# Transformer forward pass: mixer heads, memory attention, feed-forward, gMLP and latent attention

A Trainium2 kernel in Tile, and a series of changes to it. Each change is traced through the code, then its result is given.

The kernel takes 512 tokens of 1024 features through fox and sb attention heads, memory attention, a convolutional feed-forward block, a gMLP, two MLPs and a latent attention layer; fp32 operands are split into high and low F32R parts that `mm3` multiplies in three matmuls. `weave` merges Python generators by nominal times and so fixes the code order; `manual_schedule` keeps PE and SP in that order, the other engines take ready work, and Tile's semaphores enforce the dependences that the code order implies. PSUM is shared out as three "f", two "s", two "t" and one "o" bank. The pools' slots nearly fill the 208 KiB per partition that the Trainium skill (SBUF — State Buffer) leaves usable: fourteen "s8" tiles in `mlp` (eight of hT, four of xT, two of x) take 112, two slots of seven `p_t2` tags 28, four "wh"/"wl" pairs 32, three "ch"/"cl" pairs 12, two "pp" 10, two "wst" 8 and six 512-byte constants 3, together 205. A fifth "wh"/"wl" pair would add 8 and a third `p_t2` slot 14, so "wh" has exactly four slots and "kp" exactly two.

## The inputs

The reference program's inputs, by name, type and shape:

~~~text
x: float32 [1, 512, 1024]
mem: float32 [1, 256, 1024]
attn_norm_g: float32 [1, 1024]
w_in: float32 [1, 1024, 3080]
b_forget: float32 [1, 8]
fox_out_g: float32 [1, 512]
sb_out_g: float32 [1, 512]
w_out: float32 [1, 1024, 1024]
xattn_norm_g: float32 [1, 1024]
mem_norm_g: float32 [1, 1024]
w_mq: float32 [1, 1024, 1024]
w_mkv: float32 [1, 1024, 2048]
w_mo: float32 [1, 1024, 1024]
ffn_norm_g: float32 [1, 1024]
w_up: float32 [1, 1024, 5632]
conv_w: float32 [1, 3, 5632]
conv_b: float32 [1, 5632]
w_down: float32 [1, 2816, 1024]
final_norm_g: float32 [1024]
positions_2: int32 [1, 512]
norm_mix_g_2: float32 [2, 1024]
norm_mlp_g_2: float32 [2, 1024]
a_w_in_2: float32 [1, 1024, 4096]
a_ln_v_g_2: float32 [1, 2048]
a_ln_v_b_2: float32 [1, 2048]
a_w_s_2: float32 [1, 8, 128, 128]
a_b_s_2: float32 [1, 8, 128]
a_w_out_2: float32 [1, 2048, 1024]
b_w_q_a_2: float32 [1, 1024, 384]
b_q_norm_g_2: float32 [1, 384]
b_w_q_b_2: float32 [1, 384, 1536]
b_w_o_2: float32 [1, 1024, 1024]
kv_src_norm_g_2: float32 [1024]
kv_w_a_2: float32 [1024, 320]
kv_a_norm_g_2: float32 [256]
kv_w_b_2: float32 [256, 2048]
mlp_w1_2: float32 [2, 1024, 4096]
mlp_w2_2: float32 [2, 4096, 1024]
final_norm_g_2: float32 [1024]
~~~

## The kernel

This version passes the check below. Parts that the changes do not touch are left out, as marked.

~~~python
import heapq
import itertools
import math
from contextlib import ExitStack
import numpy as np
import concourse.bass as bass
import concourse.tile as tile
from concourse import mybir
from concourse._compat import with_exitstack
F32 = mybir.dt.float32
F32R = mybir.dt.float32r
BF16 = mybir.dt.bfloat16
I32 = mybir.dt.int32
AF = mybir.ActivationFunctionType
ALU = mybir.AluOpType
AX = mybir.AxisListType
PSUM = bass.MemoryType.PSUM
DRAM = bass.MemoryType.DRAM
P = 128
T = 512
NB = 4
D = 1024
EPS = 1e-6
BIG = 1e30
D_FF = 2816
GATE = 2048
MAGIC = 12582912.0
BANKS = {"f": 3, "s": 2, "t": 2, "o": 1}
# ... lines 29 to 37 left out
class Pair:
    def __init__(self, his, los, per):
        self.his, self.los, self.per = his, los, per
    def extend(self, other):
        self.his += other.his
        self.los += other.los
    def at(self, k):
        i, j = divmod(k, self.per)
        return self.his[i][:, j], self.los[i][:, j]
def weave(*lanes):
    heap = [(t0 + 0.5 * (t1 - t0) / n, i, 0) for i, (t0, t1, n, _) in enumerate(lanes)]
    heapq.heapify(heap)
    while heap:
        t, i, k = heapq.heappop(heap)
        t0, t1, n, gen = lanes[i]
        if next(gen, None) is not None:
            heapq.heappush(heap, (t0 + (k + 1.5) * (t1 - t0) / n, i, k + 1))
def run(gen):
    for _ in gen:
        pass
class Kernel:
    def __init__(self, ctx, tc, a, out):
        self.tc, self.nc, self.a, self.out = tc, tc.nc, a, out
        pool = lambda name, bufs, **kw: ctx.enter_context(tc.tile_pool(name=name, bufs=bufs, **kw))
# ... lines 62 to 71 left out
    def s8(self, shape, dt=F32):
        return self.p_s8.tile(shape, dt, tag="s8", name="s8")
    def t2(self, tag, shape=(P, T), dt=F32):
        return self.p_t2.tile(list(shape), dt, tag=tag, name=tag)
    def pp(self, n=1280):
        return self.p_pp.tile([P, n], F32, tag="pp", name="pp")
    def sm(self, n):
        return self.p_sm.tile([P, n], F32, tag=f"sm{n}", name="sm")
    def ps(self, tag):
        return self.p_ps.tile([P, T], F32, tag=tag, name="ps_" + tag, bufs=BANKS[tag])
    def bank(self, m):
        return self.ps("fffsstto"[m])
    def xc(self, m):
        return self.x[m // 4][:, m % 4]
    def split(self, hi, lo, src, scale=None):
        nc = self.nc
        if scale is None:
            nc.scalar.copy(hi, src)
            nc.vector.tensor_sub(lo, src, hi.bitcast(F32))
        else:
            nc.scalar.activation(hi, src, AF.Copy, scale=scale)
            nc.vector.scalar_tensor_tensor(lo, src, scale, hi.bitcast(F32), op0=ALU.mult, op1=ALU.subtract)
    def weights(self, src, shape, gain=None):
        k, n = shape
        st = self.p_wst.tile([P, k, n], F32, tag="wst", name="wst")
        self.nc.sync.dma_start(st, src)
        h = self.p_w.tile([P, k, n], F32R, tag="wh", name="wh")
        l = self.p_w.tile([P, k, n], F32R, tag="wl", name="wl")
# ... lines 100 to 104 left out
        return h, l
    def w_cols(self, w, c0, n=128):
        return self.w_rows(w, 0, w.shape[0] // P, c0, n)
    def w_rows(self, w, r0, nk, c0, n, gain=None):
        return self.weights(w[r0:r0 + nk * P, c0:c0 + n].rearrange("(k p) n -> p k n", p=P), (nk, n), gain)
    def mm3(self, out, a, b, first, last):
        mm = self.nc.tensor.matmul
        (ah, al), (bh, bl) = a, b
        mm(out, lhsT=ah, rhs=bh, start=first, stop=False)
        mm(out, lhsT=ah, rhs=bl, start=False, stop=False)
        mm(out, lhsT=al, rhs=bh, start=False, stop=last)
    def tform(self, ps, w, x, nk, cols=slice(0, T)):
        h, l = w
        for k in range(nk):
            xh, xl = x.at(k)
            self.mm3(ps[:, cols], (h[:, k], l[:, k]), (xh[:, cols], xl[:, cols]), k == 0, k == nk - 1)
            self.tick()
            yield 1
    def tokens(self, ps, units, per, x, nk, blocks):
        for k in range(nk):
            for b in blocks:
                xh, xl = x.at(k)
                h, l = units[k // per]
                cols = slice(b * P, (b + 1) * P)
                n = h.shape[-1]
                self.mm3(ps[b][:, 0:n], (xh[:, cols], xl[:, cols]), (h[:, k % per], l[:, k % per]), k == 0, k == nk - 1)
                self.tick()
                yield 1
    def tick(self):
        self.steps += 1
        while self.later and self.later[0][0] <= self.steps:
            self.later.pop(0)[1]()
        if not self.later:
            self.flush()
    def flush(self):
        todo, self.waiting = self.waiting, []
        for f in todo:
            f()
    def when_normed(self, f):
        if self.later:
            self.waiting.append(f)
        else:
            f()
    def new_T(self, nk=8, width=T):
        per = min(nk, 2048 // width)
        n = -(-nk // per)
        his = [self.s8([P, per, width], F32R) for _ in range(n)]
        los = [self.s8([P, per, width], F32R) for _ in range(n)]
        return Pair(his, los, per)
    def split_chunk(self, src):
        h = self.p_c.tile([P, T], F32R, tag="ch", name="ch")
        l = self.p_c.tile([P, T], F32R, tag="cl", name="cl")
        self.split(h, l, src)
        return h, l
    def down(self, act, w, nk, evac, tail=3, groups=(range(8),)):
        for ms in groups:
            n = len(ms)
            ps = {m: self.bank(m) for m in ms}
            per = min(2, 8 // n)
            units = {}
            def operands(k):
                if k % per == 0:
                    units[0] = self.w_rows(w, k * P, per, ms[0] * P, n * P)
                h, l = units[0]
                return act(k), (h[:, k % per], l[:, k % per])
            def step(k, m, ak, wk):
                s = slice((m - ms[0]) * P, (m - ms[0] + 1) * P)
                self.mm3(ps[m], (wk[0][:, s], wk[1][:, s]), ak, k == 0, k == nk - 1)
            for k in range(nk - tail):
                ak, wk = operands(k)
                for m in sorted(ms, key=lambda m: (m < 3, m)):
                    step(k, m, ak, wk)
                    yield 1
            ops = [(k, *operands(k)) for k in range(nk - tail, nk)]
            for m in ms:
                for k, ak, wk in ops:
                    step(k, m, ak, wk)
                    yield 1
                evac(m, ps[m])
    def gain_rows(self, tag, g, n=T):
        t = self.t2(tag, [P, n])
        self.nc.sync.dma_start(t, g.partition_broadcast(P))
        return t
    def rstd_from(self, ms, n=1):
        r = self.sm(n)
        self.nc.gpsimd.tensor_tensor(r, ms, self.m_half[:, 0:n], op=ALU.pow)
        return r
    def rstd(self, srcs, n, spares, scale=1.0):
        nc = self.nc
        ss = self.sm(2)
        for h, (src, sp) in enumerate(zip(srcs, spares)):
            nc.scalar.activation(sp, src, AF.Square, scale=scale, accum_out=ss[:, h:h + 1])
        ms = self.sm(1)
        nc.vector.tensor_scalar(ms, ss[:, 0:1], 1.0 / n, EPS, op0=ALU.mult, op1=ALU.add)
        if len(srcs) == 2:
            nc.vector.scalar_tensor_tensor(ms, ss[:, 1:2], 1.0 / n, ms, op0=ALU.mult, op1=ALU.add)
        return self.rstd_from(ms)
# ... lines 202 to 209 left out
    def mean_sq(self, acc, n, eps=EPS, bank="o"):
# ... lines 211 to 216 left out
        return ms
    def spread(self, col, bank="o"):
        nc = self.nc
        nb = col.shape[1]
        d = self.t2("sq", [P, nb, P])
        nc.vector.tensor_tensor(d, self.ident.unsqueeze(1).to_broadcast([P, nb, P]),
                                col.unsqueeze(2).to_broadcast([P, nb, P]), op=ALU.mult)
        ps = self.ps(bank)
        nc.tensor.matmul(ps[:, 0:nb * P], lhsT=self.ones, rhs=d.rearrange("p b t -> p (b t)"), start=True, stop=True)
        r = self.t2("row")
        nc.scalar.copy(r[:, 0:nb * P], ps[:, 0:nb * P])
        return r
    def boundary(self, g, rows=True):
        nc = self.nc
        xT, acc = self.new_T(), self.t2("acc")
        def evac(m, ps):
            xm = self.xc(m)
            nc.vector.tensor_add(xm, ps, xm)
            self.split(*xT.at(m), xm, scale=None if g is None else g[:, m:m + 1])
            self.squares(acc, xm, m == 0, m == 7)
            if m == 7:
                self.norm = n = {"xT": xT}
                def col():
                    n["col"] = self.rstd_from(self.mean_sq(acc, D), NB)
                def row():
                    n["row"] = self.spread(n["col"])
                self.later = [(self.steps + 5, col)] + [(self.steps + 11, row)] * rows
        return evac
    def probs_T(self, probs, j, causal=True):
# ... lines 246 to 250 left out
        h = self.p_c.tile([P, T], F32R, tag="ch", name="ch")
        l = self.p_c.tile([P, T], F32R, tag="cl", name="cl")
        self.split(h[:, s], l[:, s], pt[:, s])
        return s, h[:, s], l[:, s]
    def attend(self, rows, nj, causal, products):
        prev = None
        for j in range(nj):
# ... lines 258 to 265 left out
    def prob_rows(self):
        p = self.pp()
        return [p[:, 64 * i * (i + 1):64 * i * (i + 1) + P * (i + 1)] for i in range(NB)]
    def consts(self):
        a, nc, c = self.a, self.nc, self.const
        self.ident = c.tile([P, P], F32, name="ident")
# ... lines 272 to 274 left out
        self.ones = c.tile([P, P], F32, name="ones")
        nc.vector.memset(self.ones, 1.0)
        self.m_half = c.tile([P, 4], F32, name="m_half")
        nc.vector.memset(self.m_half, -0.5)
        self.causal = c.tile([P, P], F32, name="causal")
# ... lines 280 to 282 left out
        self.chunk = c.tile([P, P], F32, name="chunk")
        nc.vector.memset(self.chunk, 0.0)
        nc.vector.memset(self.chunk[0:64, 64:128], -BIG)
    def columns(self, name, rows):
# ... lines 287 to 295 left out
        t = self.const.tile([P, n], F32, name=name)
        nc.vector.tensor_copy(t, ps[:, 0:n])
        return t
    def run(self):
        a, nc = self.a, self.nc
        self.steps, self.later, self.waiting = 0, [], []
        self.begin()
        self.mixers()
        self.memory()
        self.ffn()
        self.gmlp()
        self.mlp(0)
        self.mla()
        self.mlp(1)
    def begin(self):
        a, nc = self.a, self.nc
        vec = lambda v: v.rearrange("(c p) -> c p", p=P)
        st = [self.s8([P, 2, D]) for _ in range(2)]
        xs = [st[b // 2][:, b % 2] for b in range(NB)]
        load = lambda b: nc.sync.dma_start(xs[b], a["x"][0, b * P:(b + 1) * P, :])
        load(0)
        self.consts()
        g = self.columns("g_attn", [vec(a["attn_norm_g"][0])])
        load(1)
        self.x = [self.s8([P, 4, T]) for _ in range(2)]
        xT = self.new_T()
        col = self.const.tile([P, NB], F32, name="col0")
        n = self.norm = {"xT": xT, "col": col}
        v = [self.s8([P, NB, 4, 2, 64], F32R) for _ in range(2)]
        values = None
        for b in range(NB):
            self.ingest(b, xs[b], g, xT, self.x)
            col_b = self.block_rstd(xs[b])
            nc.vector.tensor_copy(col[:, b:b + 1], col_b)
            if values is None:
                values = self.vproj(v, 1024)
            if b:
                run(next(values))
            if b + 2 < NB:
                load(b + 2)
        run(next(values))
        n["row"] = self.spread(col)
        self.x_dram = self.p_d.tile([2, P, 4 * T], F32, name="x_dram")
        for h in range(2):
            nc.scalar.dma_start(self.x_dram[h], self.x[h].rearrange("p k t -> p (k t)"))
        names = [("fox", a["fox_out_g"][0]), ("sb", a["sb_out_g"][0]), ("mem", a["mem_norm_g"][0]),
                 ("xattn", a["xattn_norm_g"][0]), ("ffn", a["ffn_norm_g"][0]), ("final", a["final_norm_g"]),
                 ("mix0", a["norm_mix_g_2"][0]), ("mlp0", a["norm_mlp_g_2"][0]), ("mix1", a["norm_mix_g_2"][1]),
                 ("kv", a["kv_src_norm_g_2"]), ("mlp1", a["norm_mlp_g_2"][1])]
        g = self.columns("gains", [vec(v) for _, v in names])
        self.g, i = {}, 0
        for nm, w in names:
            k = w.shape[0] // P
            self.g[nm] = g[:, i:i + k]
            i += k
        self.v_fox = v
    def ingest(self, b, xb, g, xT, keep=None):
        nc = self.nc
        cols = slice(b * P, (b + 1) * P)
        for h in range(2):
            ps = self.ps("f" if keep is None else "st"[h])
            for j in range(4):
                m = 4 * h + j
                nc.tensor.transpose(ps[:, j * P:(j + 1) * P], xb[:, m * P:(m + 1) * P], self.ident)
            pv = ps.rearrange("p (k t) -> p k t", k=4)
            xg = self.t2("f", [P, 4, P])
            nc.vector.tensor_tensor(xg, pv, g[:, 4 * h:4 * h + 4].unsqueeze(2).to_broadcast([P, 4, P]), op=ALU.mult)
            i, k = divmod(4 * h, xT.per)
            self.split(xT.his[i][:, k:k + 4, cols], xT.los[i][:, k:k + 4, cols], xg)
            if keep is not None:
                nc.scalar.copy(keep[h][:, :, cols], pv)
    def block_rstd(self, xb):
        return self.rstd([xb[:, 0:512], xb[:, 512:1024]], D, [self.t2("sq") for _ in range(2)])
    def vproj(self, v, c0):
        w, n = self.a["w_in"][0], self.norm
        units = [self.w_rows(w, 2 * u * P, 2, c0, 512) for u in range(4)]
        def block(b):
            ps = {b: self.ps("f")}
            yield from self.tokens(ps, units, 2, n["xT"], 8, [b])
            for h in range(2):
                src = ps[b][:, 256 * h:256 * h + 256].rearrange("p (h d) -> p h d", h=4)
                self.split(v[h][:, b, :, 0], v[h][:, b, :, 1], src, scale=n["col"][:, b:b + 1])
        for b in range(NB):
            yield block(b)
    def forget(self):
        a, nc, n = self.a, self.nc, self.norm
        w = a["w_in"][0]
        st = self.p_wst.tile([P, 8, P], F32, tag="wst", name="wst")
        nc.gpsimd.memset(st, 0.0)
        nc.sync.dma_start(st[:, :, 0:8], w[:, 3072:3080].rearrange("(k p) n -> p k n", p=P))
        h = self.p_w.tile([P, 8, P], F32R, tag="wh", name="wh")
        l = self.p_w.tile([P, 8, P], F32R, tag="wl", name="wl")
        self.split(h, l, st)
        ps = self.ps("f")
        run(self.tform(ps, (h, l), n["xT"], 8))
        bf = self.const.tile([8, 1], F32, name="bf")
        nc.sync.dma_start(bf, a["b_forget"][0].rearrange("(h o) -> h o", o=1))
        u, e = self.t2("kp"), self.t2("ex")
        nc.vector.tensor_mul(u[0:8], ps[0:8], n["row"][0:8])
        nc.vector.tensor_scalar(u[0:8], u[0:8], bf, None, op0=ALU.add)
        nc.vector.tensor_scalar(e[0:8], u[0:8], -1.0, None, op0=ALU.mult)
        nc.vector.tensor_tensor(e[0:8], u[0:8], e[0:8], op=ALU.min)
        nc.scalar.activation(e[0:8], e[0:8], AF.Exp)
        nc.scalar.activation(e[0:8], e[0:8], AF.Ln, bias=1.0)
        nc.vector.scalar_tensor_tensor(u[0:8], u[0:8], 0.0, e[0:8], op0=ALU.min, op1=ALU.subtract)
        c = self.t2("kp")
        nc.vector.tensor_tensor_scan(c[0:8], self.ones[0:8, 0:1].to_broadcast([8, T]), u[0:8], 0.0,
                                     op0=ALU.mult, op1=ALU.add)
        nc.vector.tensor_scalar(c[0:8], c[0:8], -8.0, None, op0=ALU.mult)
        d = self.p_d.tile([8, T], F32, name="cdram")
        nc.scalar.dma_start(d, c[0:8])
        return d
    def qk_pair(self, pr):
        nc, n = self.nc, self.norm
        q0 = pr * P if pr < 4 else 1536 + (pr - 4) * P
        ws = [self.w_cols(self.a["w_in"][0], c) for c in (q0, q0 + 512)]
        t = self.s8([P, 4, T], F32R)
        ql = self.t2("ql", dt=F32R)
        for which in range(2):
            ps, f = self.ps("f"), self.t2("f")
            yield from self.tform(ps, ws[which], n["xT"], 8)
            nc.vector.tensor_mul(f, ps, n["row"])
            for e in range(2):
                s, o = slice(64 * e, 64 * e + 64), slice(64 - 64 * e, 128 - 64 * e)
                nc.scalar.copy(t[s, 2 * which + e], f[s])
                if which == 0:
                    nc.scalar.copy(t[o, e], f[s])
                    nc.vector.tensor_sub(ql[s], f[s], t[s, e].bitcast(F32))
                else:
                    nc.vector.tensor_sub(t[o, 2 + e], f[s], t[s, 2 + e].bitcast(F32))
        self.qk[pr] = t, ql
    def scores(self, ps, qk, e, i):
        mm = self.nc.tensor.matmul
        t, ql = qk
        n, s = (i + 1) * P, slice(64 * e, 64 * e + 64)
        cols = slice(i * P, (i + 1) * P)
        mm(ps[:, :n], lhsT=t[:, e, cols], rhs=t[:, 2 + e, :n], start=True, stop=False)
        mm(ps[:, :n], lhsT=ql[s, cols], rhs=t[s, 2 + e, :n], start=False, stop=True)
    def fox_head(self, hd, cd):
        nc, e = self.nc, hd % 2
        cb, cm = self.t2("kp"), self.t2("ex")
        nc.scalar.dma_start(cb, cd[hd].partition_broadcast(P))
        nc.gpsimd.tensor_add(cm.rearrange("p (i k) -> p i k", i=NB), cb.rearrange("p (i k) -> p i k", i=NB),
                             self.causal.unsqueeze(1).to_broadcast([P, NB, P]))
        self.rows[hd] = rows = self.prob_rows()
        for i, p in enumerate(rows):
            ps = self.ps("s")
            self.scores(ps, self.qk[hd // 2], e, i)
            m, n, init = self.sm(1), i * P, -3.0e38
            if i:
                m0 = self.sm(1)
                nc.vector.tensor_tensor_reduce(out=p[:, :n], in0=ps[:, :n], in1=cb[:, :n], scale=1.0, scalar=init,
                                               op0=ALU.add, op1=ALU.max, accum_out=m0)
                init = m0
            s = slice(n, n + P)
            nc.vector.tensor_tensor_reduce(out=p[:, s], in0=ps[:, s], in1=cm[:, s], scale=1.0, scalar=init,
                                           op0=ALU.add, op1=ALU.max, accum_out=m)
            nm, rs, r = self.sm(1), self.sm(1), self.sm(1)
            nc.vector.tensor_scalar(nm, m, -0.125, None, op0=ALU.mult)
            nc.scalar.activation(p, p, AF.Exp, bias=nm, scale=0.125, accum_out=rs)
            nc.vector.reciprocal(r, rs)
            nc.vector.tensor_scalar(p, p, r, None, op0=ALU.mult)
            yield 1
    def sb_head(self, hd):
        nc, e = self.nc, hd % 2
        self.rows[8 + hd] = rows = self.prob_rows()
        for i, sg in enumerate(rows):
            n = (i + 1) * P
            ps = self.ps("s")
# ... lines 465 to 476 left out
    def mix_head(self, hd, v, mixed, acc):
        nc, mm = self.nc, self.nc.tensor.matmul
        pr, e = hd % 8 // 2, hd % 2
        po = self.ps("o")
        def products(j, part):
            s, h, l = part
            vw = v[hd % 8 // 4][:, j, hd % 4].rearrange("p x d -> p (x d)")
            mm(po[:, s], lhsT=vw, rhs=h, start=j == 0, stop=False)
            mm(po[:, s], lhsT=vw, rhs=l, start=False, stop=j == NB - 1)
        yield from self.attend(self.rows[hd], NB, True, products)
        s, o = slice(64 * e, 64 * e + 64), slice(64 - 64 * e, 128 - 64 * e)
        nc.scalar.copy(mixed[s, pr], po[o])
        nc.vector.tensor_add(mixed[s, pr], po[s], mixed[s, pr])
        if e == 1:
            self.squares(acc, mixed[:, pr], pr == 0, pr == 3)
    def mixers(self):
        a, nc = self.a, self.nc
        self.qk, self.rows = {}, {}
        cd = self.forget()
        run(self.qk_pair(0))
        mixed = [self.s8([P, 4, T]) for _ in range(2)]
        accs = [self.t2("acc") for _ in range(2)]
        v_sb = [self.s8([P, NB, 4, 2, 64], F32R) for _ in range(2)]
        def fillers():
            yield from self.qk_pair(1)
            yield from self.qk_pair(2)
            for block in self.vproj(v_sb, 2560):
                yield from block
            yield from self.qk_pair(3)
            yield from self.qk_pair(4)
            yield from self.qk_pair(5)
            mem = self.memory_keys()
            yield from itertools.islice(mem, 18)
            yield from self.qk_pair(6)
            yield from itertools.islice(mem, 8)
            yield from self.qk_pair(7)
            yield from mem
            yield from self.memory_values()
        def normed(kind, bank):
            col = self.rstd_from(self.mean_sq(accs[kind], 512, bank=bank), NB)
            yield 1
            row = self.spread(col, bank)
            for pr in range(4):
                m = mixed[kind][:, pr]
                nc.vector.scalar_tensor_tensor(m, m, self.g[("fox", "sb")[kind]][:, pr:pr + 1], row,
                                               op0=ALU.mult, op1=ALU.mult)
            yield 1
        fill = fillers()
        lanes = [(-0.4, 5.5, 80, itertools.islice(fill, 80)), (5.5, 16.8, 132, fill), (9.4, 10.2, 2, normed(0, "f"))]
        for hd in range(16):
            kind = hd // 8
            v = (self.v_fox, v_sb)[kind]
            lanes.append((hd, hd + 0.8, 4, self.fox_head(hd, cd) if kind == 0 else self.sb_head(hd - 8)))
            lanes.append((hd + 1, hd + 2, 8, self.mix_head(hd, v, mixed[kind], accs[kind])))
        weave(*lanes)
        self.x = [self.s8([P, 4, T]) for _ in range(2)]
        for h in range(2):
            nc.scalar.dma_start(self.x[h].rearrange("p k t -> p (k t)"), self.x_dram[h])
        out = self.down(lambda k: self.split_chunk(mixed[k // 4][:, k % 4]), a["w_out"][0], 8,
                        self.boundary(self.g["xattn"]), groups=(range(3), range(3, 8)))
        weave((0, 1, 64, out), (0.04, 0.14, 2, normed(1, "o")))
    def memory_keys(self):
        a, nc = self.a, self.nc
        wkv = a["w_mkv"][0]
        st = self.s8([P, 2, D])
        for b in range(2):
            nc.sync.dma_start(st[:, b], a["mem"][0, b * P:(b + 1) * P, :])
        self.memT = memT = self.new_T(8, 256)
        self.m_col = col = self.const.tile([P, 2], F32, name="m_col")
        for b in range(2):
            self.ingest(b, st[:, b], self.g["mem"], memT)
            nc.vector.tensor_copy(col[:, b:b + 1], self.block_rstd(st[:, b]))
            yield 1
        row = self.spread(col, "f")
        self.mk = Pair([self.s8([P, 8, 256], F32R)], [self.s8([P, 8, 256], F32R)], 8)
        for c in range(8):
            w = self.w_cols(wkv, c * P)
            ps, f = self.ps("f"), self.t2("f")
            for i, _ in enumerate(self.tform(ps, w, memT, 8, slice(0, 256))):
                if i % 2:
                    yield 1
            nc.vector.tensor_mul(f[:, 0:256], ps[:, 0:256], row[:, 0:256])
            self.split(*self.mk.at(c), f[:, 0:256])
    def memory_values(self):
        a, col = self.a, self.m_col
# ... lines 562 to 569 left out
    def memory(self):
# ... lines 571 to 574 left out
        def queries(h):
            ws = [self.w_cols(wq, (2 * h + c) * P) for c in range(2)]
            qs[h] = q = self.s8([P, 4, T], F32R)
            for c in range(2):
                ps = self.ps("f")
                yield from self.tform(ps, ws[c], n["xT"], 8)
                def evac(c=c, ps=ps):
                    f = self.t2("f")
                    nc.vector.tensor_mul(f, ps, n["row"])
                    self.split(q[:, 2 * c], q[:, 2 * c + 1], f)
                self.when_normed(evac)
        def scores(h):
            q = qs[h]
            p = self.pp()
            rows[h] = [p[:, 256 * i:256 * i + 256] for i in range(NB)]
            for i, pi in enumerate(rows[h]):
                ps = self.ps("s")
                cols = slice(i * P, (i + 1) * P)
                for c in range(2):
                    self.mm3(ps[:, 0:256], (q[:, 2 * c, cols], q[:, 2 * c + 1, cols]), self.mk.at(2 * h + c), c == 0, c == 1)
                m, nm, rs, r = (self.sm(1) for _ in range(4))
                nc.vector.reduce_max(m, ps[:, 0:256], axis=AX.X)
                nc.vector.tensor_scalar(nm, m, -0.0625, None, op0=ALU.mult)
                nc.scalar.activation(pi, ps[:, 0:256], AF.Exp, bias=nm, scale=0.0625, accum_out=rs)
                nc.vector.reciprocal(r, rs)
                nc.vector.tensor_scalar(pi, pi, r, None, op0=ALU.mult)
                yield 1
        def outputs(h):
            if h % 2 == 0:
                oT.extend(self.new_T(4))
            parts = [self.probs_T(rows[h], 0, False)]
            yield 1
            parts.append(self.probs_T(rows[h], 1, False))
            yield 1
            for c in range(2):
                po = self.ps("o")
                s = slice(256 * h + P * c, 256 * h + P * c + P)
                for j, (_, ph, pl) in enumerate(parts):
                    self.mm3(po, (self.mv.his[0][:, j, s], self.mv.los[0][:, j, s]), (ph, pl), j == 0, j == 1)
                    yield 1
                self.split(*oT.at(2 * h + c), po)
        out = self.down(oT.at, a["w_mo"][0], 8, self.boundary(self.g["ffn"]), groups=(range(3), range(3, 8)))
        lanes = [(-2, -1, 16, queries(0)), (-1, 0, 16, queries(1)), (0, 1, 16, queries(2)), (1, 2, 16, queries(3)),
                 (2.4, 3.0, 6, itertools.islice(out, 6)), (3.0, 3.4, 6, itertools.islice(out, 6)),
                 (3.4, 4.1, 3, itertools.islice(out, 3))]
        for h in range(4):
            lanes.append((h, h + 0.6, 4, scores(h)))
            lanes.append((h + 0.7, h + 1.3, 6, outputs(h)))
        weave(*lanes)
        run(out)
    def ffn(self):
        a, nc, n = self.a, self.nc, self.norm
        wu, wd = a["w_up"][0], a["w_down"][0]
        vec = lambda v: v.rearrange("(c p) -> c p", p=P)
        w01 = self.columns("w01", [vec(a["conv_w"][0, i]) for i in range(2)])
        w2b = self.columns("w2b", [vec(a["conv_w"][0, 2]), vec(a["conv_b"][0])])
        hT = [self.s8([P, 4, T]) for _ in range(6)]
        held = {}
        def evac(ch, ps):
            u, y = self.t2("f"), self.t2(("kp", "ex")[ch >= 22])
            nc.vector.tensor_mul(u, ps, n["row"])
            nc.scalar.activation(y, u, AF.Identity, bias=w2b[:, 44 + ch:45 + ch], scale=w2b[:, ch:ch + 1])
            for d in (1, 2):
# ... lines 638 to 653 left out
        def evac(m, ps):
            xm, zg = self.xc(m), self.t2("f")
            nc.vector.tensor_add(xm, ps, xm)
            nc.scalar.activation(zg, xm, AF.Copy, scale=g1[:, m:m + 1])
            self.split(*xT.at(m), zg, scale=g2[:, m:m + 1])
            self.squares(acc, xm, m == 0, m == 7)
            self.squares(acc1, zg, m == 0, m == 7)
        run(self.down(lambda k: self.split_chunk(hT[k // 4][:, k % 4]), wd, 22, evac))
        new = self.norm = {"xT": xT}
        r1 = self.const.tile([P, NB], F32, name="r1")
        def cols():
# ... lines 665 to 667 left out
            nc.vector.tensor_mul(ms, ms, r1)
            nc.vector.tensor_scalar(ms, ms, EPS, None, op0=ALU.add)
            new["col"] = self.const.tile([P, NB], F32, name="col1")
            nc.vector.tensor_mul(new["col"], self.rstd_from(ms, NB), r1)
        def residual():
            row = self.spread(r1)
            for m in range(8):
                nc.vector.scalar_tensor_tensor(self.xc(m), self.xc(m), g1[:, m:m + 1], row, op0=ALU.mult, op1=ALU.mult)
        def rows():
            new["row"] = self.spread(new["col"])
        at = self.steps
        self.later = [(at + 7, cols), (at + 16, rows), (at + 26, residual)]
    def mlp(self, i):
        a, nc, n = self.a, self.nc, self.norm
        w1, w2 = a["mlp_w1_2"][i], a["mlp_w2_2"][i]
        hT = [self.s8([P, 4, T]) for _ in range(8)]
        def evac(c, ps):
            t = self.t2("f")
            nc.vector.scalar_tensor_tensor(t, ps, 0.0, n["row"], op0=ALU.max, op1=ALU.mult)
            nc.scalar.activation(hT[c // 4][:, c % 4], t, AF.Square)
        for c in range(32):
            w, ps = self.w_cols(w1, c * P), self.ps("f")
            run(self.tform(ps, w, n["xT"], 8))
            self.when_normed(lambda c=c, ps=ps: evac(c, ps))
        act = lambda k: self.split_chunk(hT[k // 4][:, k % 4])
        if i == 0:
            run(self.down(act, w2, 32, self.boundary(None, rows=False)))
        else:
            self.last_down(act, w2, 32)
    def last_down(self, act, w, nk, tail=3):
        a, nc = self.a, self.nc
        ps = [[self.bank(2 * b + h) for h in range(2)] for b in range(NB)]
        def operands(k):
            h, l = self.w_rows(w, k * P, 1, 0, D)
            return act(k), (h[:, 0], l[:, 0])
        def step(k, b, ak, wk):
            cols = slice(b * P, (b + 1) * P)
            for h in range(2):
                s = slice(h * 512, (h + 1) * 512)
                self.mm3(ps[b][h], (ak[0][:, cols], ak[1][:, cols]), (wk[0][:, s], wk[1][:, s]), k == 0, k == nk - 1)
        for k in range(nk - tail):
            ak, wk = operands(k)
            for b in (2, 3, 0, 1):
                step(k, b, ak, wk)
                if k == 4:
                    for m in range(8):
                        nc.tensor.matmul(ps[b][m // 4][:, (m % 4) * P:(m % 4 + 1) * P], lhsT=self.xc(m)[:, b * P:(b + 1) * P],
                                         rhs=self.ident, start=False, stop=False)
        ops = [(k, *operands(k)) for k in range(nk - tail, nk)]
        g = [self.gain_rows("ql", a["final_norm_g_2"][512 * h:512 * h + 512]) for h in range(2)]
        for b in range(NB):
            for k, ak, wk in ops:
                step(k, b, ak, wk)
            os_ = [self.t2(t) for t in ("kp", "ex")]
            r = self.rstd(ps[b], D, os_)
            for h, o in enumerate(os_):
                nc.vector.scalar_tensor_tensor(o, ps[b][h], r, g[h], op0=ALU.mult, op1=ALU.mult)
                nc.sync.dma_start(self.out[0, b * P:(b + 1) * P, 512 * h:512 * h + 512], o)
    def gmlp(self):
        a, nc, n = self.a, self.nc, self.norm
        w = a["a_w_in_2"][0]
        v = [self.s8([P, GATE]) for _ in range(NB)]
        stats = self.const.tile([P, NB, 4, 6], F32, name="stats")
        for q in range(4):
            ps = [self.bank(4 * (q % 2) + b) for b in range(NB)]
            units = [self.w_rows(w, 2 * u * P, 2, GATE + 512 * q, 512) for u in range(4)]
            run(self.tokens(ps, units, 2, n["xT"], 8, range(NB)))
            for b in range(NB):
                vs = v[b][:, 512 * q:512 * q + 512]
                nc.scalar.activation(vs, ps[b], AF.Gelu, scale=n["col"][:, b:b + 1])
                nc.vector.bn_stats(stats[:, b, q], vs)
        wsp = [self.t2(t, [P, 2, 2, P], F32R) for t in ("kp", "kp", "ex", "ex")]
        bs = [self.t2("ql", [P, 4, P]) for _ in range(2)]
        sums = [self.t2("acc", [P, 4, P]) for _ in range(2)]
        def spatial_weights(q):
            st = self.pp(512).rearrange("p (g j) -> p g j", g=4)
            nc.sync.dma_start(st, a["a_w_s_2"][0, 4 * q:4 * q + 4].rearrange("g i j -> i g j"))
            ps = self.ps("t")
            for g in range(4):
                nc.vector.memset(st[0:64, g, 64:128], 0.0)
                nc.tensor.transpose(ps[:, g * P:(g + 1) * P], st[:, g], self.ident)
            wT = self.t2("sq")
            nc.scalar.copy(wT, ps)
            for g2 in range(2):
                t = wsp[2 * q + g2]
                self.split(t[:, :, 0], t[:, :, 1], wT[:, 256 * g2:256 * g2 + 256].rearrange("p (g i) -> p g i", g=2))
            ps = self.ps("t")
            nc.tensor.matmul(ps, lhsT=self.ones, rhs=wT, start=True, stop=True)
            nc.scalar.copy(sums[q].rearrange("p g i -> p (g i)"), ps)
            nc.sync.dma_start(bs[q].rearrange("p g i -> p (g i)"),
                              a["a_b_s_2"][0, 4 * q:4 * q + 4].rearrange("g i -> (g i)").partition_broadcast(P))
        vec = lambda x: x.rearrange("(c p) -> c p", p=P)
        ln = self.columns("ln", [vec(a["a_ln_v_g_2"][0]), vec(a["a_ln_v_b_2"][0])])
        for b in range(NB):
            mv, ms, nmr = self.sm(2), self.sm(1), self.sm(1)
            nc.vector.bn_aggr(mv, stats[:, b])
            nc.vector.tensor_scalar(ms, mv[:, 1:2], EPS, None, op0=ALU.add)
            r = self.rstd_from(ms)
            nc.vector.scalar_tensor_tensor(nmr, mv[:, 0:1], -1.0, r, op0=ALU.mult, op1=ALU.mult)
# ... lines 767 to 773 left out
        def gate(c):
            w_c, ps, t = self.w_cols(w, c * P), self.ps("f"), self.t2("f")
            yield from self.tform(ps, w_c, n["xT"], 8)
            nc.vector.tensor_mul(t, ps, n["row"])
            nc.scalar.activation(uT[c // 4][:, c % 4], t, AF.Gelu)
        def spatial(c):
            g = c // 2
            h = self.p_c.tile([P, NB, P], F32R, tag="ch", name="ch")
            l = self.p_c.tile([P, NB, P], F32R, tag="cl", name="cl")
# ... lines 783 to 820 left out
    def rope_tables(self):
        a, nc, v = self.a, self.nc, self.nc.vector
        pi = self.const.tile([P, NB], I32, name="pos_i")
        nc.sync.dma_start(pi, a["positions_2"][0].rearrange("(b p) -> p b", p=P))
        inv = self.const.tile([P, 32], F32, name="inv")
        nc.sync.dma_start(inv, a["inv_freq"].partition_broadcast(P))
        pos = self.const.tile([P, NB], F32, name="pos")
# ... lines 828 to 834 left out
        for name, turn in (("cos", 0.25), ("sin", 0.0)):
# ... lines 836 to 849 left out
            t = self.const.tile([P, NB, 32], F32, name=name)
# ... lines 851 to 861 left out
    def mla(self):
# ... lines 863 to 905 left out
        kv, ops, rows = {}, {}, {}
        def values(pr):
            u = self.w_rows(wkv, 0, 2, 512 * pr, 512)
            v = self.s8([P, NB, 2, 256], F32R)
# ... lines 910 to 931 left out
        def queries(hd):
            qk = ops[hd][0]
            wq = self.weights(wqb[:, :, hd, 0:128], (3, 128))
            t = self.t2("f")
            for b in range(NB):
                nc.gpsimd.tensor_copy(t[:, b * P:(b + 1) * P].rearrange("p (o d) -> p o d", o=2),
                                      qpe[:, b, 64 * hd:64 * hd + 64].unsqueeze(1).to_broadcast([P, 2, 64]))
            ps = self.ps("f")
            yield from self.tform(ps, wq, cq, 3)
            self.split(qk[:, 0], qk[:, 1], ps)
            pt = self.ps("f")
            for b in range(NB):
                nc.tensor.transpose(pt[:, b * P:(b + 1) * P], t[:, b * P:(b + 1) * P], self.ident)
            qp = self.t2("ql", dt=F32R)
            nc.scalar.copy(qp, pt)
            nc.vector.tensor_sub(qp[64:128], pt[64:128], qp[64:128].bitcast(F32))
            ops[hd].append(qp)
            yield 1
        def prepare(hd):
            if hd % 2 == 0 and hd > 2:
                yield from values(hd // 2)
            yield from keys(hd)
            yield from queries(hd)
# ... lines 955 to 979 left out
        def scores(hd):
            qk, qp = ops[hd]
            rows[hd] = self.prob_rows()
            for i, p in enumerate(rows[hd]):
                ps = self.ps("s")
                m, cols = (i + 1) * P, slice(i * P, (i + 1) * P)
                self.mm3(ps[:, :m], (qk[:, 0, cols], qk[:, 1, cols]), (qk[:, 2, :m], qk[:, 3, :m]), True, False)
                nc.tensor.matmul(ps[:, :m], lhsT=qp[:, cols], rhs=kph[:, :m], start=False, stop=False)
                nc.tensor.matmul(ps[:, :m], lhsT=qp[0:64, cols], rhs=kpl[0:64, :m], start=False, stop=True)
                mx, nm, init = self.sm(1), self.sm(1), -3.0e38
                s = slice(i * P, m)
                if i:
                    init = self.sm(1)
                    nc.vector.reduce_max(init, ps[:, :i * P], axis=AX.X)
                nc.vector.tensor_tensor_reduce(out=p[:, s], in0=ps[:, s], in1=self.chunk, scale=1.0, scalar=init,
                                               op0=ALU.add, op1=ALU.max, accum_out=mx)
                nc.vector.tensor_scalar(nm, mx, -scale, None, op0=ALU.mult)
                ra, r = self.sm(2), self.sm(1)
                nc.scalar.activation(p[:, s], p[:, s], AF.Exp, bias=nm, scale=scale, accum_out=ra[:, 0:1])
                rs = ra[:, 0:1]
                if i:
                    nc.scalar.activation(p[:, :i * P], ps[:, :i * P], AF.Exp, bias=nm, scale=scale,
                                         accum_out=ra[:, 1:2])
                    rs = self.sm(1)
                    nc.vector.tensor_add(rs, ra[:, 0:1], ra[:, 1:2])
                nc.vector.reciprocal(r, rs)
                nc.vector.tensor_scalar(p, p, r, None, op0=ALU.mult)
                yield 1
        def outputs(hd):
            if hd % 4 == 0:
                oT.extend(self.new_T(4))
            v, e = kv[hd // 2][1], hd % 2
            po = self.ps("o")
            def products(j, part):
                s, ph, pl = part
                self.mm3(po[:, s], tuple(v[:, j, x, e * P:e * P + P] for x in range(2)), (ph, pl), j == 0, j == NB - 1)
            yield from self.attend(rows[hd], NB, True, products)
            self.split(*oT.at(hd), po)
        out = self.down(oT.at, a["b_w_o_2"][0], 8, self.boundary(self.g["mlp1"]), groups=(range(3), range(3, 8)))
        lanes = [(7.4, 8.2, 9, itertools.islice(out, 9)), (8.2, 9, 6, itertools.islice(out, 6))]
        for hd in range(8):
            if hd >= 2:
                lanes.append((hd - 1.6, hd - 0.6, 8, prepare(hd)))
            lanes.append((hd, hd + 0.85, 4, scores(hd)))
            lanes.append((hd + 1.05, hd + 2, 8, outputs(hd)))
        weave(*lanes)
        run(out)
@with_exitstack
def tile_kernel(ctx: ExitStack, tc: tile.TileContext, a, out):
    k = Kernel(ctx, tc, a, out)
    with tc.manual_schedule(engines={mybir.EngineType.PE, mybir.EngineType.SP}):
        k.run()
def kernel(**inputs):
    import concourse.bacc as bacc
    from concourse.bass_utils import run_bass_kernel_spmd
    nc = bacc.Bacc("TRN2", target_bir_lowering=False, num_devices=1)
    given = {name: np.ascontiguousarray(v) for name, v in inputs.items()}
    given["inv_freq"] = (10000.0 ** (-np.arange(0, 64, 2) / 64.0)).astype(np.float32)
    arrays, aps = {}, {}
    for name, v in given.items():
        arrays[f"in_{name}"] = v
        aps[name] = nc.dram_tensor(f"in_{name}", v.shape, mybir.dt.from_np(v.dtype), kind="ExternalInput").ap()
    out = nc.dram_tensor("out_x", (1, T, D), F32, kind="ExternalOutput").ap()
    with tile.TileContext(nc) as tc:
        tile_kernel(tc, aps, out)
    r = run_bass_kernel_spmd(nc, [arrays], core_ids=[0])
    return r.results[0]["out_x"]
~~~

## The check

Each version is built for the chip and then run in the instruction-level simulator with its race detector on. The run must end, and the outputs must be finite and agree with the reference within bounds. A version can fail by a data race (a PSUM bank conflict among them), a semaphore race, a deadlock, NaN or inf, wrong values, a read of memory that it has not written, or a refusal by the build. The simulator fills memory that was never written with NaN and refuses most reads of bytes that still belong to an earlier tile. Tile gives a tile its slot at its first write; tiles of one tag take their slots in the order in which the code first writes them, while other ready work may be reordered; a deadlock over slots is found when the kernel is built.

## Change 1, to the kernel above

~~~diff
--- before.py
+++ after.py
@@ -403,7 +403,7 @@
                                      op0=ALU.mult, op1=ALU.add)
         nc.vector.tensor_scalar(c[0:8], c[0:8], -8.0, None, op0=ALU.mult)
         d = self.p_d.tile([8, T], F32, name="cdram")
-        nc.scalar.dma_start(d, c[0:8])
+        nc.sync.dma_start(d, c[0:8])
         return d
     def qk_pair(self, pr):
         nc, n = self.nc, self.norm
@@ -434,7 +434,7 @@
     def fox_head(self, hd, cd):
         nc, e = self.nc, hd % 2
         cb, cm = self.t2("kp"), self.t2("ex")
-        nc.scalar.dma_start(cb, cd[hd].partition_broadcast(P))
+        nc.sync.dma_start(cb, cd[hd].partition_broadcast(P))
         nc.gpsimd.tensor_add(cm.rearrange("p (i k) -> p i k", i=NB), cb.rearrange("p (i k) -> p i k", i=NB),
                              self.causal.unsqueeze(1).to_broadcast([P, NB, P]))
         self.rows[hd] = rows = self.prob_rows()
~~~

The change issues the store of c into the DRAM tile d and the broadcast loads of cb from the sync queue instead of the scalar queue. Two things are to be checked: whether every load of cb is held until the store into d has landed, and whether each "kp" slot that a cb load waits for is released without needing a later SP instruction.

`forget` stores c into `d = self.p_d.tile([8, T], F32, name="cdram")`, and every `fox_head` loads `cd[hd]`, one 2 KiB row of it. The Trainium skill (DMA: Bandwidth & Descriptors) says that a shared queue does not order a reading DMA behind a writing one; only the full completion count of 16 shows that the data has landed. d is a Tile tile, so Tile puts that wait in front of each load, whichever queue issues it.

"kp" has two slots, first taken by u and c. Head 0's cb takes u's slot, last read by the scan that fills c. Head 1's takes c's, last read by the store, an earlier SP instruction. From head 2 on, the load stands at hd + 0.1 and waits for head hd - 2, whose last row is coded at hd - 1.3. That row needs weights loaded earlier on SP, an "s" bank, and a "pp" tile, which from head 4 on mix_head(hd - 4) left at hd - 2.31. Every release therefore depends on earlier SP instructions only.

Verdict: it passes the check.

Result: the version passed the check.

## Change 2, on top of change 1

~~~diff
--- before.py
+++ after.py
@@ -337,7 +337,7 @@
         n["row"] = self.spread(col)
         self.x_dram = self.p_d.tile([2, P, 4 * T], F32, name="x_dram")
         for h in range(2):
-            nc.scalar.dma_start(self.x_dram[h], self.x[h].rearrange("p k t -> p (k t)"))
+            nc.sync.dma_start(self.x_dram[h], self.x[h].rearrange("p k t -> p (k t)"))
         names = [("fox", a["fox_out_g"][0]), ("sb", a["sb_out_g"][0]), ("mem", a["mem_norm_g"][0]),
                  ("xattn", a["xattn_norm_g"][0]), ("ffn", a["ffn_norm_g"][0]), ("final", a["final_norm_g"]),
                  ("mix0", a["norm_mix_g_2"][0]), ("mlp0", a["norm_mlp_g_2"][0]), ("mix1", a["norm_mix_g_2"][1]),
@@ -500,9 +500,12 @@
         def fillers():
             yield from self.qk_pair(1)
             yield from self.qk_pair(2)
-            for block in self.vproj(v_sb, 2560):
-                yield from block
+            values = self.vproj(v_sb, 2560)
+            for _ in range(2):
+                yield from next(values)
             yield from self.qk_pair(3)
+            for _ in range(2):
+                yield from next(values)
             yield from self.qk_pair(4)
             yield from self.qk_pair(5)
             mem = self.memory_keys()
@@ -521,8 +524,7 @@
                 nc.vector.scalar_tensor_tensor(m, m, self.g[("fox", "sb")[kind]][:, pr:pr + 1], row,
                                                op0=ALU.mult, op1=ALU.mult)
             yield 1
-        fill = fillers()
-        lanes = [(-0.4, 5.5, 80, itertools.islice(fill, 80)), (5.5, 16.8, 132, fill), (9.4, 10.2, 2, normed(0, "f"))]
+        lanes = [(-0.4, 16.8, 214, fillers()), (9.4, 10.2, 2, normed(0, "f"))]
         for hd in range(16):
             kind = hd // 8
             v = (self.v_fox, v_sb)[kind]
@@ -531,7 +533,7 @@
         weave(*lanes)
         self.x = [self.s8([P, 4, T]) for _ in range(2)]
         for h in range(2):
-            nc.scalar.dma_start(self.x[h].rearrange("p k t -> p (k t)"), self.x_dram[h])
+            nc.sync.dma_start(self.x[h].rearrange("p k t -> p (k t)"), self.x_dram[h])
         out = self.down(lambda k: self.split_chunk(mixed[k // 4][:, k % 4]), a["w_out"][0], 8,
                         self.boundary(self.g["xattn"]), groups=(range(3), range(3, 8)))
         weave((0, 1, 64, out), (0.04, 0.14, 2, normed(1, "o")))
@@ -616,7 +618,7 @@
         out = self.down(oT.at, a["w_mo"][0], 8, self.boundary(self.g["ffn"]), groups=(range(3), range(3, 8)))
         lanes = [(-2, -1, 16, queries(0)), (-1, 0, 16, queries(1)), (0, 1, 16, queries(2)), (1, 2, 16, queries(3)),
                  (2.4, 3.0, 6, itertools.islice(out, 6)), (3.0, 3.4, 6, itertools.islice(out, 6)),
-                 (3.4, 4.1, 3, itertools.islice(out, 3))]
+                 (3.4, 4.1, 6, itertools.islice(out, 6))]
         for h in range(4):
             lanes.append((h, h + 0.6, 4, scores(h)))
             lanes.append((h + 0.7, h + 1.3, 6, outputs(h)))
@@ -676,7 +678,7 @@
         def rows():
             new["row"] = self.spread(new["col"])
         at = self.steps
-        self.later = [(at + 7, cols), (at + 16, rows), (at + 26, residual)]
+        self.later = [(at + 7, cols), (at + 16, rows), (at + 40, residual)]
     def mlp(self, i):
         a, nc, n = self.a, self.nc, self.norm
         w1, w2 = a["mlp_w1_2"][i], a["mlp_w2_2"][i]
@@ -696,6 +698,7 @@
             self.last_down(act, w2, 32)
     def last_down(self, act, w, nk, tail=3):
         a, nc = self.a, self.nc
+        g = [self.gain_rows("ql", a["final_norm_g_2"][512 * h:512 * h + 512]) for h in range(2)]
         ps = [[self.bank(2 * b + h) for h in range(2)] for b in range(NB)]
         def operands(k):
             h, l = self.w_rows(w, k * P, 1, 0, D)
@@ -714,7 +717,6 @@
                         nc.tensor.matmul(ps[b][m // 4][:, (m % 4) * P:(m % 4 + 1) * P], lhsT=self.xc(m)[:, b * P:(b + 1) * P],
                                          rhs=self.ident, start=False, stop=False)
         ops = [(k, *operands(k)) for k in range(nk - tail, nk)]
-        g = [self.gain_rows("ql", a["final_norm_g_2"][512 * h:512 * h + 512]) for h in range(2)]
         for b in range(NB):
             for k, ak, wk in ops:
                 step(k, b, ak, wk)
@@ -740,7 +742,7 @@
         bs = [self.t2("ql", [P, 4, P]) for _ in range(2)]
         sums = [self.t2("acc", [P, 4, P]) for _ in range(2)]
         def spatial_weights(q):
-            st = self.pp(512).rearrange("p (g j) -> p g j", g=4)
+            st = self.t2("sq", [P, 4, P])
             nc.sync.dma_start(st, a["a_w_s_2"][0, 4 * q:4 * q + 4].rearrange("g i j -> i g j"))
             ps = self.ps("t")
             for g in range(4):
@@ -1027,7 +1029,7 @@
 @with_exitstack
 def tile_kernel(ctx: ExitStack, tc: tile.TileContext, a, out):
     k = Kernel(ctx, tc, a, out)
-    with tc.manual_schedule(engines={mybir.EngineType.PE, mybir.EngineType.SP}):
+    with tc.manual_schedule(engines={mybir.EngineType.PE}):
         k.run()
 def kernel(**inputs):
     import concourse.bacc as bacc
~~~

The change moves the x_dram transfers to sync, frees SP's order, merges and reorders the fillers, lengthens memory's last out lane, delays residual, and relocates the final gain and spatial-weight loads. Two things are to be checked: whether bank "o" is obtainable where residual calls spread, and whether oT.at(6) and oT.at(7) are written before the woven out steps read them.

gmlp's `tokens` ticks 8 × 4 = 32 times per q, so at + 40 is the eighth tick of q = 1, whose banks are "s", "t", "t" and "o". ps[3] takes the single "o" bank at tick 36 and frees it after tick 64, yet the matmul of `spread(r1)` stands at tick 40 in PE's order. The bank cannot be had there.

With six steps the last out lane reads k = 6 and k = 7 at 3.925 and 4.042; outputs(3) writes oT.at(6) at 4.15 and oT.at(7) at 4.35. These reads precede their writes.

Both lie behind mixers. `values` fills all four "wh" slots, and blocks 2 and 3 read every unit again. Ahead of those two blocks qk_pair(3) needs a fifth "wh" tile for `nc.scalar.copy(hi, src)`. Its slot comes after block 3's matmuls; PE, still in code order, has qk_pair(3)'s matmuls first, and these wait for that tile. Freeing SP moves no matmul. The build stops on this circle, before gmlp and before any read is simulated.

Verdict: it deadlocks.

Result: the version deadlocked.

~~~text
DeadlockException: Deadlock detected!
Tile wh_1101 (needed by I-1103, InstTensorCopy from kernel.py::89) is waiting for a slot of tag 'wh' (without tag= or offset=, a tile's tag is its name) of pool 'w' (bufs=4); all of that tag's slots are held by wh_895, wh_901, wh_907, wh_913.
Tile wst_1490 (needed by I-1491, InstDMACopy from kernel.py::97) is waiting for a slot of tag 'wst' (without tag= or offset=, a tile's tag is its name) of pool 'wst' (bufs=2); all of that tag's slots are held by wst_1099, wst_1105.
Tile kp_1345 (needed by I-1347, InstDMACopy from kernel.py::437) is waiting for a slot of tag 'kp' (without tag= or offset=, a tile's tag is its name) of pool 't2' (bufs=2); all of that tag's slots are held by kp_1035, kp_1191.
[cut]
~~~

## Change 3, on top of change 1

~~~diff
--- before.py
+++ after.py
@@ -337,7 +337,7 @@
         n["row"] = self.spread(col)
         self.x_dram = self.p_d.tile([2, P, 4 * T], F32, name="x_dram")
         for h in range(2):
-            nc.scalar.dma_start(self.x_dram[h], self.x[h].rearrange("p k t -> p (k t)"))
+            nc.sync.dma_start(self.x_dram[h], self.x[h].rearrange("p k t -> p (k t)"))
         names = [("fox", a["fox_out_g"][0]), ("sb", a["sb_out_g"][0]), ("mem", a["mem_norm_g"][0]),
                  ("xattn", a["xattn_norm_g"][0]), ("ffn", a["ffn_norm_g"][0]), ("final", a["final_norm_g"]),
                  ("mix0", a["norm_mix_g_2"][0]), ("mlp0", a["norm_mlp_g_2"][0]), ("mix1", a["norm_mix_g_2"][1]),
@@ -434,7 +434,7 @@
     def fox_head(self, hd, cd):
         nc, e = self.nc, hd % 2
         cb, cm = self.t2("kp"), self.t2("ex")
-        nc.sync.dma_start(cb, cd[hd].partition_broadcast(P))
+        nc.scalar.dma_start(cb, cd[hd].partition_broadcast(P))
         nc.gpsimd.tensor_add(cm.rearrange("p (i k) -> p i k", i=NB), cb.rearrange("p (i k) -> p i k", i=NB),
                              self.causal.unsqueeze(1).to_broadcast([P, NB, P]))
         self.rows[hd] = rows = self.prob_rows()
~~~

The change stores self.x into x_dram from the sync queue and returns fox_head's broadcast load of cb to the scalar queue. Two things are to be checked: whether the scalar-queue load of cb waits for the sync-queue store into d to land, and whether the x_dram stores, in SP's code order, wait only on work that needs no later SP load.

`nc.sync.dma_start(d, c[0:8])` is the only writer of d, and `nc.scalar.dma_start(cb, cd[hd].partition_broadcast(P))` reads row hd of it. The two leave from different sequencers, but d is a `p_d` tile, so Tile records the read after the write and the scalar sequencer waits for the store's completion semaphore before it issues a load. The store needs c, which comes from forget's weight and bf loads, both earlier on SP.

The x_dram stores follow `n["row"] = self.spread(col)`. Each reads self.x[h], filled by four `nc.scalar.copy(keep[h][:, :, cols], pv)`, one per block. Their transposes read xs[0] to xs[3], whose four loads all stand earlier on SP. On PE, ingest(3) stands behind value blocks 0 and 1; those need the four units, loaded at b = 1 into exactly four "wh" slots. The "s" and "t" banks are freed by the multiply and the copy of the same ingest. The gains loads come after the stores and feed none of this, so SP moves on.

Verdict: it passes the check.

Result: the version passed the check.

## Change 4, to the kernel above

~~~diff
--- before.py
+++ after.py
@@ -322,18 +322,14 @@
         col = self.const.tile([P, NB], F32, name="col0")
         n = self.norm = {"xT": xT, "col": col}
         v = [self.s8([P, NB, 4, 2, 64], F32R) for _ in range(2)]
-        values = None
+        values = self.vproj(v, 1024, load)
         for b in range(NB):
             self.ingest(b, xs[b], g, xT, self.x)
-            col_b = self.block_rstd(xs[b])
-            nc.vector.tensor_copy(col[:, b:b + 1], col_b)
-            if values is None:
-                values = self.vproj(v, 1024)
-            if b:
-                run(next(values))
-            if b + 2 < NB:
-                load(b + 2)
-        run(next(values))
+            block = next(values)
+            if b == 0:
+                run(itertools.islice(block, 7))
+            nc.vector.tensor_copy(col[:, b:b + 1], self.block_rstd(xs[b]))
+            run(block)
         n["row"] = self.spread(col)
         self.x_dram = self.p_d.tile([2, P, 4 * T], F32, name="x_dram")
         for h in range(2):
@@ -366,9 +362,13 @@
                 nc.scalar.copy(keep[h][:, :, cols], pv)
     def block_rstd(self, xb):
         return self.rstd([xb[:, 0:512], xb[:, 512:1024]], D, [self.t2("sq") for _ in range(2)])
-    def vproj(self, v, c0):
+    def vproj(self, v, c0, load=lambda b: None):
         w, n = self.a["w_in"][0], self.norm
-        units = [self.w_rows(w, 2 * u * P, 2, c0, 512) for u in range(4)]
+        units = []
+        for u in range(4):
+            units.append(self.w_rows(w, 2 * u * P, 2, c0, 512))
+            if u < 3:
+                load(u + 1)
         def block(b):
             ps = {b: self.ps("f")}
             yield from self.tokens(ps, units, 2, n["xT"], 8, [b])
@@ -414,7 +414,10 @@
         for which in range(2):
             ps, f = self.ps("f"), self.t2("f")
             yield from self.tform(ps, ws[which], n["xT"], 8)
-            nc.vector.tensor_mul(f, ps, n["row"])
+            if which == 0 and pr >= 4:
+                f = ps
+            else:
+                nc.vector.tensor_mul(f, ps, n["row"])
             for e in range(2):
                 s, o = slice(64 * e, 64 * e + 64), slice(64 - 64 * e, 128 - 64 * e)
                 nc.scalar.copy(t[s, 2 * which + e], f[s])
~~~

The change issues the x block loads inside vproj, starts the first value block before its block_rstd, and passes ps directly as f for queries with pr >= 4. Two things are to be checked: whether each xs[b] is loaded before ingest and block_rstd read it, and whether the queries that sb_head's scores use carry the normalisation they need without the n["row"] multiply.

load(0) and load(1) stand before the loop. The first `next(values)`, at b = 0, runs vproj's body, which calls load(1), load(2) and load(3) between the unit loads. xs[1] is loaded twice with the same rows, and ingest(1) to ingest(3) and their block_rstd come later in the code, so Tile orders them. col[:, b:b + 1] is also written before the split that scales by it: for b = 0 the islice stops after 7 of 8 yields.

`ingest` multiplies x by g only, so xT carries no rstd. In qk_pair the per-token rstd enters solely through `nc.vector.tensor_mul(f, ps, n["row"])`. For which == 0 and pr >= 4, `f = ps` sends the raw projection into t and ql. These are columns 1536 and up, the queries of the eight sb heads. The diff touches no line of sb_head, which in the kernel above works on multiplied queries.

Each sb score is therefore off by a factor 1/rstd of its token. Probabilities are not linear in scores, so normed(1, "o") cannot cancel this, and mixed[1] and the output are wrong.

Verdict: it gives wrong values.

Result: the version gave wrong values.

~~~text
output 0 (1, 512, 1024): relative error 2.981e-01 (under 2e-2 is asked for); farthest at (0, 461, 286): -2.872340202331543 for 0.3802645802497864
~~~

## Change 5, to the kernel above

~~~diff
--- before.py
+++ after.py
@@ -521,8 +521,7 @@
                 nc.vector.scalar_tensor_tensor(m, m, self.g[("fox", "sb")[kind]][:, pr:pr + 1], row,
                                                op0=ALU.mult, op1=ALU.mult)
             yield 1
-        fill = fillers()
-        lanes = [(-0.4, 5.5, 80, itertools.islice(fill, 80)), (5.5, 16.8, 132, fill), (9.4, 10.2, 2, normed(0, "f"))]
+        lanes = [(-0.4, 16.8, 214, fillers()), (9.4, 10.2, 2, normed(0, "f"))]
         for hd in range(16):
             kind = hd // 8
             v = (self.v_fox, v_sb)[kind]
@@ -531,7 +530,7 @@
         weave(*lanes)
         self.x = [self.s8([P, 4, T]) for _ in range(2)]
         for h in range(2):
-            nc.scalar.dma_start(self.x[h].rearrange("p k t -> p (k t)"), self.x_dram[h])
+            nc.sync.dma_start(self.x[h].rearrange("p k t -> p (k t)"), self.x_dram[h])
         out = self.down(lambda k: self.split_chunk(mixed[k // 4][:, k % 4]), a["w_out"][0], 8,
                         self.boundary(self.g["xattn"]), groups=(range(3), range(3, 8)))
         weave((0, 1, 64, out), (0.04, 0.14, 2, normed(1, "o")))
~~~

The change runs all fillers in one evenly spaced lane instead of two and reloads self.x from x_dram on the sync queue. Two things are to be checked: whether qk_pair(3) has set self.qk[3] before fox_head(6) first reads it, and whether the sync reloads get their "s8" slots and the landed x_dram data without needing a later SP instruction.

The lane spreads 214 steps over -0.4 to 16.8, so call k stands at -0.4 + (k - 0.5) × 0.0804. qk_pair(1), qk_pair(2), the four v_sb blocks and qk_pair(3) yield 16 + 16 + 32 + 16 = 80 times, so `self.qk[pr] = t, ql` for pair 3 runs in call 81, at 6.070. fox_head(6) makes its first call at 6 + 0.5 × 0.8 / 4 = 6.1 and there reads `self.qk[hd // 2]`. Pair 3 is set before it. Pairs 4 to 7 follow at 7.36, 8.64, 11.38 and 13.30, ahead of heads 8, 10, 12 and 14.

The reloads are the first writes of two new "s8" tiles. Of the older ones only the two of mixed, two of mk and two of mv are read later. xT, v_fox, v_sb, the pair tiles and memT have their last readers in the finished weave, fed by SP loads that stand before the reload. With fourteen slots, two come free. x_dram is a tile stored in `begin` from the scalar queue, so Tile holds each reload for that store's completion. No later SP instruction takes part.

Verdict: it passes the check.

Result: the version passed the check.
